# A change to a kernel

A Trainium2 kernel in Tile for eight cores. Each change is traced through the code before it is run; then its result is given, and at the end why.

## The inputs

From the reference program:

~~~python
D_MODEL = 1024
BATCH = 1
SEQ = 1024
DEPTH = 2
D_A = D_MODEL
CONV_W = 3
D_B = D_MODEL
DH_B = 128
G_B = D_B // DH_B
CHUNK = 128
D_C = D_MODEL
DH_C = 64
H_C = D_C // DH_C
QBLK = 128
IN_AB = 4 * D_A + 3 * D_B
IN_C = 4 * D_C
N_EVEN = (DEPTH + 1) // 2
N_ODD = DEPTH // 2
EPS = 1e-6
kernel_name = "hybrid_conv_sgmlp_stickbreak_adaln"
_drawn_inputs = setup_float32
def setup_float32(seed: int = 0) -> dict:
    key = jax.random.key(0)
    ks = jax.random.split(key, 16)
    def nrm(k, shape, scale):
        return jax.random.normal(k, shape, jnp.float32) * scale
    return {
        "x": nrm(ks[0], (BATCH, SEQ, D_MODEL), 1.0),
        "c": nrm(ks[1], (BATCH, D_MODEL), 1.0),
        "ln_g": 1.0 + nrm(ks[2], (DEPTH, D_MODEL), 0.1),
        "ada_w": nrm(ks[3], (DEPTH, D_MODEL, 3 * D_MODEL), D_MODEL ** -0.5),
        "ada_b": nrm(ks[4], (DEPTH, 3 * D_MODEL), 0.1),
        "w_in_ab": nrm(ks[5], (N_EVEN, D_MODEL, IN_AB), D_MODEL ** -0.5),
        "conv_w": nrm(ks[6], (N_EVEN, CONV_W, D_A), CONV_W ** -0.5),
        "sg_norm": 1.0 + nrm(ks[7], (N_EVEN, G_B, DH_B), 0.1),
        "sg_w": nrm(ks[8], (N_EVEN, G_B, CHUNK, CHUNK), CHUNK ** -0.5),
        "sg_b": 1.0 + nrm(ks[9], (N_EVEN, G_B, CHUNK), 0.1),
        "w_out_ab": nrm(ks[10], (N_EVEN, D_A + D_B, D_MODEL), (D_A + D_B) ** -0.5),
        "w_in_c": nrm(ks[11], (N_ODD, D_MODEL, IN_C), D_MODEL ** -0.5),
        "q_norm": 1.0 + nrm(ks[12], (N_ODD, DH_C), 0.1),
        "k_norm": 1.0 + nrm(ks[13], (N_ODD, DH_C), 0.1),
        "w_out_c": nrm(ks[14], (N_ODD, D_C, D_MODEL), D_C ** -0.5),
    }
def setup_float32(seed=0):
    import zlib
    import numpy as np
    out = dict(_drawn_inputs(seed))
    spreads = {}
    factors = {'q_norm': 5.259, 'k_norm': 4.702}
    for name, (base, spread) in spreads.items():
        noise = np.random.default_rng([zlib.crc32(name.encode()), seed]).standard_normal(out[name].shape)
        drawn = base * np.exp(spread * noise) if base else spread * noise
        out[name] = __import__('jax').numpy.asarray(drawn.astype(out[name].dtype))
    for name, factor in factors.items():
        out[name] = (out[name] * factor).astype(out[name].dtype)
    return out
def setup_inputs():
    return {k: jnp.asarray(v).astype(jnp.bfloat16) for k, v in setup_float32(0).items()}
~~~

## The kernel

This version passes the check below.

~~~python
from concourse import bass, mybir
dt = mybir.dt
AF = mybir.ActivationFunctionType
ALU = mybir.AluOpType
ET = mybir.EngineType
BF, FP = dt.bfloat16, dt.float32
S8 = ("core_a", "core_b", "hbm")
GROUPS = [list(range(8))]
EPS = 1e-6
NEG = -60000.0
D = 1024
HT = 512
OT = 64
LNEXP = "natural_log_exp_and_others"
def input_shard_spec():
    return {
        "ada_w": (None, None, S8),
        "ada_b": (None, S8),
        "conv_w": (None, None, S8),
        "sg_norm": (None, S8, None),
        "sg_w": (None, S8, None, None),
        "sg_b": (None, S8, None),
    }
def kernel(tc, ins, outs):
    nc = tc.nc
    out = outs[0]
    pe, act, dve, pool, sp = nc.tensor, nc.scalar, nc.vector, nc.gpsimd, nc.sync
    x = ins["x"][0]
    def after(i, j, sync=True):
        cls = mybir.DependencyClass.Sync if sync else mybir.DependencyClass.NoSync
        tc.add_manual_dep(i.ins, j.ins.name, mybir.DependencyInfo(cls, mybir.DependencyReason.DATA), reason="order")
    with tc.sbuf_pool(name="sb", bufs=1) as sb, tc.sbuf_pool(name="wk", bufs=3) as wk, tc.psum_pool(
        name="ps", bufs=1
    ) as ps, tc.manual_schedule(engines={ET.PE, ET.Activation, ET.DVE, ET.Pool}):
        def pair(name, dtype=FP):
            return ps.tile([128, 2, HT], dtype, name=name, tag="pp", bufs=3)
        def obank(name, shape=(128, HT)):
            return ps.tile(list(shape), FP, name=name, tag="o", bufs=1)
        def misc(shape, dtype, name):
            return ps.tile(shape, dtype, name=name, tag="misc", bufs=1)
        def allgather(dst, src, pat, stream, kw="repeat"):
            with tc.collective(replica_groups=GROUPS, shared_outs=[dst], sems=1, stream=stream) as cc:
                (r,) = cc.sems
                inc = cc.remote_dma_broadcast_einops(dst, src, remote_sem=r, **{kw: pat})
                cc.wait_inc(r, inc, acquire=[dst])
        last = [None]
        def load(dst, src, gate=None):
            i = sp.dma_start(out=dst, in_=src)
            if last[0] is not None:
                after(i, last[0], sync=False)
            if gate is not None:
                after(i, gate)
            last[0] = i
            return i
        rows = sb.tile([35, 128], BF, name="rows")
        act.dma_start(out=rows[0:8, :], in_=ins["c"][0].rearrange("(k p) -> k p", p=128))
        act.dma_start(out=rows[8:24, :], in_=ins["ln_g"].rearrange("l (k p) -> (l k) p", p=128))
        act.dma_start(out=rows[24:30, :], in_=ins["ada_b"].rearrange("l (k p) -> (l k) p", p=128))
        act.dma_start(out=rows[30:33, :], in_=ins["conv_w"][0])
        for i, nm in ((33, "q_norm"), (34, "k_norm")):
            for h in range(2):
                act.dma_start(out=rows[i : i + 1, h * 64 : h * 64 + 64], in_=ins[nm][:, :])
        ada = [sb.tile([128, 8, 384], BF, name=f"ada{l}") for l in range(2)]
        adav = ins["ada_w"].rearrange("l (k p) c -> l p k c", p=128)
        pid = sp.partition_id()
        xo = sb.tile([128, D], BF, name="xo")
        xov = x.rearrange("(c r i) d -> r c i d", c=4, r=8)[bass.ds(pid, 1)]
        for c in range(4):
            load(xo[32 * c : 32 * c + 32, :], xov[:, c, :, :].rearrange("o i d -> (o i) d"))
        load(ada[0][:], adav[0])
        w0 = [sb.tile([128, 8, 128], BF, name=f"w0_{j}", tag=f"w0_{j}") for j in range(7)]
        w0v = ins["w_in_ab"][0].rearrange("(k p) (j r c) -> j p k r c", p=128, j=7, r=8)
        w1 = [sb.tile([128, 8, 128], BF, name=f"w1_{j}") for j in range(4)]
        w1v = ins["w_in_c"][0].rearrange("(k p) (j r c) -> j p k r c", p=128, j=4, r=8)
        def load_slice(w, v, j, gate=None):
            return load(w[j][:], v[j][:, :, bass.ds(pid, 1), :].rearrange("p k o c -> p k (o c)"), gate)
        JB, JC, JX, JZ, JU, JV, JG = range(7)
        QJ, KJ, VJ, ZJ = range(4)
        load_slice(w0, w0v, JZ)
        load_slice(w0, w0v, JG)
        def const(name, v):
            t = sb.tile([128, 128], BF, name=name)
            pool.memset(t[:], v)
            return t
        ones = const("ones", 1.0)
        ident = sb.tile([128, 128], BF, name="ident")
        pool.affine_select(ident[:], ones[:], [[-1, 128]], ALU.is_equal, 0.0, base=0, channel_multiplier=1)
        mhalf = sb.tile([128, 4], FP, name="mhalf")
        pool.memset(mhalf[:], -0.5)
        epst = sb.tile([128, 1], FP, name="epst")
        pool.memset(epst[:], EPS)
        ssq = wk.tile([128, 1], FP, name="ssq")
        junk = wk.tile([128, D], BF, name="junk", tag="b1k", bufs=5)
        act.activation(junk[:], xo[:], AF.Square, accum_out=ssq[:])
        pt = misc([128, 35], BF, "pt")
        pe.transpose(pt[:], rows[:], ident[0:35, 0:35])
        colv = sb.tile([128, 35], FP, name="colv")
        dve.tensor_copy(colv[:], pt[:])
        cact = sb.tile([128, 8], BF, name="cact")
        act.activation(cact[:], colv[:, 0:8], AF.Silu)
        ms = wk.tile([128, 1], FP, name="ms")
        dve.tensor_scalar(ms[:], ssq[:], 1.0 / D, EPS, ALU.mult, ALU.add)
        rs = wk.tile([128, 1], FP, name="rs")
        pool.tensor_tensor(rs[:], ms[:], mhalf[:, 0:1], ALU.pow)
        xhat = wk.tile([128, D], BF, name="xhat", tag="b1k", bufs=5)
        dve.tensor_scalar(xhat[:], xo[:], rs[:], None, ALU.mult)
        px = pair("px", BF)
        pxv = px[:].rearrange("p a b -> p (a b)").rearrange("p (k t) -> p k t", k=8)
        po = pair("po", BF)
        pov = po[:].rearrange("p a b -> p (a b)").rearrange("p (k t) -> p k t", k=8)
        xhT = [sb.tile([128, 8, OT], BF, name=f"xhT{h}") for h in range(2)]
        def mod_matvec(l):
            pm = misc([128, 3], FP, f"pm{l}")
            for b in range(3):
                for k in range(8):
                    pe.matmul(pm[:, b : b + 1], ada[l][:, k, b * 128 : b * 128 + 128], cact[:, k : k + 1], start=k == 0, stop=k == 7)
            mm = sb.tile([128, 3], FP, name=f"modm{l}")
            i = dve.tensor_tensor(mm[:], pm[:], colv[:, 24 + 3 * l : 27 + 3 * l], ALU.add)
            ma = sb.tile([128, 8, 3], FP, name=f"moda{l}")
            allgather(ma[:], mm[:], "R p f -> S p R f", f"mod{l}")
            return ma, i
        def mod_finish(l, ma):
            mv = sb.tile([128, 24], FP, name=f"modv{l}")
            dve.tensor_copy(mv[:], ma[:].rearrange("p r b -> p (r b)"))
            a = sb.tile([128, 8], FP, name=f"a{l}")
            dve.scalar_tensor_tensor(a[:], mv[:, 8:16], 1.0, colv[:, 8 + 8 * l : 16 + 8 * l], ALU.add, ALU.mult)
            return a, mv[:, 0:8], mv[:, 16:24]
        for k in range(8):
            pe.transpose(pxv[:, k, :], xhat[:, k * 128 : k * 128 + 128], ident[:])
        dve.tensor_copy(xhT[0][:], pxv[:, :, 0:OT])
        xg = [sb.tile([128, 8, 8, OT], BF, name=f"xg{h}", tag=f"xg{h}") for h in range(2)]
        act.copy(xhT[1][:], pxv[:, :, OT:128])
        ma0, mm0 = mod_matvec(0)
        for h in range(2):
            allgather(xg[h][:], xhT[h][:], "R p k f -> S p R k f", f"xa{h}")
        for k in range(8):
            pe.transpose(pov[:, k, :], xo[:, k * 128 : k * 128 + 128], ident[:])
        xoT = sb.tile([128, 8, 128], BF, name="xoT")
        act.copy(xoT[:], pov)
        for j in (JC, JX, JV, JB, JU):
            load_slice(w0, w0v, j, mm0)
        sgw = sb.tile([128, 128], BF, name="sgw")
        load(sgw[:], ins["sg_w"][0, 0])
        sgn = sb.tile([1, 128], BF, name="sgn")
        load(sgn[:], ins["sg_norm"][0])
        sgb = sb.tile([1, 128], BF, name="sgb")
        load(sgb[:], ins["sg_b"][0])
        hist = [load(ada[1][:], adav[1])]
        def paced(dst, src):
            hist.append(load(dst, src, hist[-2] if len(hist) > 1 else None))
        wo = [sb.tile([128, 8, D], BF, name=f"wo{i}", tag=f"wo{i}") for i in range(2)]
        wov = ins["w_out_ab"][0].rearrange("(b k p) c -> b p k c", p=128, b=2)
        for b in range(2):
            for i in range(4):
                paced(wo[b][:, 2 * i : 2 * i + 2, :], wov[b][:, 2 * i : 2 * i + 2, :])
        for j in range(4):
            hist.append(load_slice(w1, w1v, j, hist[-2]))
        negones = const("negones", -1.0)
        zeros = const("zeros", 0.0)
        blk = const("blk", 0.0)
        negident = sb.tile([128, 128], BF, name="negident")
        negtri = sb.tile([128, 128], BF, name="negtri")
        maskT = sb.tile([128, 128], BF, name="maskT")
        pool.affine_select(negident[:], negones[:], [[-1, 128]], ALU.is_equal, 0.0, base=0, channel_multiplier=1)
        pool.affine_select(negtri[:], negones[:], [[-1, 128]], ALU.is_gt, 0.0, base=0, channel_multiplier=1)
        pool.affine_select(maskT[:], zeros[:], [[1, 128]], ALU.is_gt, NEG, base=0, channel_multiplier=-1)
        pool.memset(blk[0:64, 0:64], 1.0)
        pool.memset(blk[64:128, 64:128], 1.0)
        pc = sb.tile([128, 2 + D], BF, name="pc")
        pool.memset(pc[:, 0:2], 0.0)
        kz = [sb.tile([128, D], BF, name=f"kz{hd}") for hd in range(2)]
        vp = [sb.tile([128, 8, 128], BF, name=f"vp{hd}") for hd in range(2)]
        for hd in range(2):
            o0 = 64 * (1 - hd)
            pool.memset(kz[hd][o0 : o0 + 64, :], 0.0)
            pool.memset(vp[hd][:, :, o0 : o0 + 64], 0.0)
        gq = sb.tile([128, 1], FP, name="gq")
        dve.tensor_scalar(gq[:], colv[:, 33:34], 0.125, None, ALU.mult)
        gk = colv[:, 34:35]
        a0, shift0, gate0 = mod_finish(0, ma0)
        h0T = [sb.tile([128, 2, 2, HT], BF, name=f"h0T{k}", tag=f"h0T{k}") for k in range(4)]
        def nat(ap):
            return ap.rearrange("p r (c i) -> p c r i", c=2)
        def modulate0(h):
            for k in range(8):
                dst = h0T[k // 2][:, k % 2, h, :].rearrange("p (c r i) -> p c r i", c=2, r=8)
                dve.tensor_scalar(dst, nat(xg[h][:, :, k, :]), a0[:, k : k + 1], shift0[:, k : k + 1], ALU.mult, ALU.add)
        def proj0(h, j, o):
            for k in range(8):
                pe.matmul(o, w0[j][:, k, :], h0T[k // 2][:, k % 2, h, :], start=k == 0, stop=k == 7)
        ym = [sb.tile([128, 8, 2, 2, 32], BF, name=f"ym{h}") for h in range(2)]
        ya = [sb.tile([128, 8, 2, OT], BF, name=f"ya{h}") for h in range(2)]
        def own(ap):
            return ap.rearrange("p (c r i) -> p c r i", c=2, r=8)
        def yview(h, b):
            return ym[h][:, :, b, :, :].rearrange("p r c i -> p c r i")
        def t512(name):
            return wk.tile([128, HT], BF, name=name, tag="t512", bufs=8)
        def gates(h):
            b = pair("zg")
            proj0(h, JZ, b[:, 0, :])
            proj0(h, JG, b[:, 1, :])
            s = wk.tile([128, 2, HT], BF, name="szg", tag="b1k", bufs=5)
            act.activation(s[:], b[:], AF.Silu)
            return s
        def conv(h, s):
            b = pair("cx")
            proj0(h, JC, b[:, 0, :])
            acs = t512("acs")
            act.copy(acs[:], b[:, 0, :])
            proj0(h, JX, b[:, 1, :])
            t0 = 2 + h * HT
            dve.tensor_tensor(pc[:, t0 : t0 + HT], b[:, 1, :], acs[:], ALU.mult)
            c0 = t512("c0")
            dve.tensor_scalar(c0[:], pc[:, t0 : t0 + HT], colv[:, 32:33], None, ALU.mult)
            c1 = t512("c1")
            dve.scalar_tensor_tensor(c1[:], pc[:, t0 - 1 : t0 - 1 + HT], colv[:, 31:32], c0[:], ALU.mult, ALU.add)
            c2 = t512("c2")
            dve.scalar_tensor_tensor(c2[:], pc[:, t0 - 2 : t0 - 2 + HT], colv[:, 30:31], c1[:], ALU.mult, ALU.add)
            c3 = t512("c3")
            dve.tensor_tensor(c3[:], c2[:], s[:, 0, :], ALU.mult)
            return c3
        def vproj(h):
            b = pair("vs")
            for i in range(4):
                for k in range(8):
                    pe.matmul(
                        b[:, 0, i * 128 : i * 128 + 128], h0T[k // 2][:, k % 2, h, i * 128 : i * 128 + 128], w0[JV][:, k, :],
                        start=k == 0, stop=k == 7,
                    )
            vss = wk.tile([128, 4], FP, name="vss")
            for i in range(4):
                vj = wk.tile([128, 128], BF, name="vj")
                act.activation(vj[:], b[:, 0, i * 128 : i * 128 + 128], AF.Square, accum_out=vss[:, i : i + 1])
            vms = wk.tile([128, 4], FP, name="vms")
            dve.tensor_scalar(vms[:], vss[:], 1.0 / 128, EPS, ALU.mult, ALU.add)
            vrs = wk.tile([128, 4], FP, name="vrs")
            pool.tensor_tensor(vrs[:], vms[:], mhalf[:], ALU.pow)
            vn = wk.tile([128, HT], BF, name="vn", bufs=2)
            for i in range(4):
                dve.scalar_tensor_tensor(
                    vn[:, i * 128 : i * 128 + 128], b[:, 0, i * 128 : i * 128 + 128], vrs[:, i : i + 1], nbc[:], ALU.mult, ALU.mult
                )
            return b, vn
        def buproj(h, s, c3):
            b = pair("bu")
            proj0(h, JB, b[:, 0, :])
            dve.tensor_tensor(yview(h, 0), own(b[:, 0, :]), own(c3[:]), ALU.mult)
            proj0(h, JU, b[:, 1, :])
            ub = t512("ub")
            dve.tensor_tensor(ub[:], b[:, 1, :], s[:, 1, :], ALU.mult)
            return ub
        def spatial(h, b, vn, ub):
            for i in range(4):
                o = b[:, 1, i * 128 : i * 128 + 128]
                pe.matmul(o, vn[:, i * 128 : i * 128 + 128], wT[:], start=True, stop=False)
                pe.matmul(o, ones[0:1, :], sgb[:], start=False, stop=True)
            dve.tensor_tensor(yview(h, 1), own(b[:, 1, :]), own(ub[:]), ALU.mult)
            allgather(
                ya[h][:].rearrange("p r b i -> p r (b i)"),
                ym[h][:].rearrange("p r b c i -> p r (b c i)"),
                "R p S f -> S p R f",
                f"y{h}",
                kw="rearrange",
            )
        modulate0(0)
        sA = gates(0)
        pw = misc([128, 128], BF, "pw")
        pe.transpose(pw[:], sgw[:], ident[:])
        wT0 = sb.tile([128, 128], BF, name="wT0")
        dve.tensor_copy(wT0[:], pw[:])
        wT = sb.tile([128, 128], BF, name="wT")
        pool.affine_select(wT[:], wT0[:], [[1, 128]], ALU.is_ge, 0.0, base=0, channel_multiplier=-1)
        pn = misc([128, 128], FP, "pn")
        pe.matmul(pn[:], ones[0:1, :], sgn[:], start=True, stop=True)
        nbc = sb.tile([128, 128], FP, name="nbc")
        dve.tensor_copy(nbc[:], pn[:])
        c3A = conv(0, sA)
        bA, vnA = vproj(0)
        ubA = buproj(0, sA, c3A)
        modulate0(1)
        spatial(0, bA, vnA, ubA)
        ma1, _ = mod_matvec(1)
        sB = gates(1)
        a1, shift1, gate1 = mod_finish(1, ma1)
        c3B = conv(1, sB)
        x1T = [sb.tile([128, 8, OT], FP, name=f"x1T{h}") for h in range(2)]
        xg1 = [sb.tile([128, 8, 8, OT], BF, name=f"xh{h}", tag=f"xg{h}") for h in range(2)]
        def bc(v):
            return v.unsqueeze(2).broadcast_to([128, 8, OT])
        def out0(h):
            b = obank("o0")
            for ct in range(8):
                for k in range(16):
                    pe.matmul(
                        b[:, ct * OT : ct * OT + OT], wo[k // 8][:, k % 8, ct * 128 : ct * 128 + 128], ya[h][:, k % 8, k // 8, :],
                        start=k == 0, stop=k == 15,
                    )
                dve.scalar_tensor_tensor(
                    x1T[h][:, ct, :], b[:, ct * OT : ct * OT + OT], gate0[:, ct : ct + 1], xoT[:, ct, h * OT : h * OT + OT],
                    ALU.mult, ALU.add,
                )
            sq = wk.tile([128, 8, OT], BF, name="sq", tag="o64", bufs=4)
            act.activation(sq[:], x1T[h][:], AF.Square)
            xa = wk.tile([128, 8, OT], FP, name="xa", tag="f1k", bufs=4)
            dve.tensor_tensor(xa[:], x1T[h][:], bc(a1[:]), ALU.mult)
            return sq, xa
        def norm1(h, sq, xa):
            pss = misc([128, OT], FP, "pss")
            for ct in range(8):
                pe.matmul(pss[:], ones[:], sq[:, ct, :], start=ct == 0, stop=ct == 7)
            lnm = wk.tile([128, OT], FP, name="lnm", bufs=2)
            act.activation(lnm[:], pss[:], AF.Ln, bias=epst[:], scale=1.0 / D)
            rstd = wk.tile([128, OT], FP, name="rstd", bufs=2)
            act.activation(rstd[:], lnm[:], AF.Exp, scale=-0.5)
            xr = wk.tile([128, 8, OT], FP, name="xr", tag="f1k", bufs=4)
            dve.tensor_tensor(xr[:], xa[:], rstd[:].unsqueeze(1).broadcast_to([128, 8, OT]), ALU.mult)
            h1 = wk.tile([128, 8, OT], BF, name="h1", tag="o64", bufs=4)
            dve.tensor_tensor(h1[:], xr[:], bc(shift1), ALU.add)
            allgather(xg1[h][:], h1[:], "R p k f -> S p R k f", f"xb{h}")
        qT = [sb.tile([128, HT], BF, name=f"qT{h}") for h in range(2)]
        zT = [sb.tile([128, HT], BF, name=f"zT{h}") for h in range(2)]
        zsp = [sb.tile([128, HT], FP, name=f"zsp{h}") for h in range(2)]
        def proj1(h, j, o):
            for k in range(8):
                pe.matmul(own(o), w1[j][:, k, :], nat(xg1[h][:, :, k, :]), start=k == 0, stop=k == 7)
        def qkproj(h):
            b = pair("qk")
            proj1(h, QJ, b[:, 0, :])
            proj1(h, KJ, b[:, 1, :])
            s = wk.tile([128, 2, HT], BF, name="qsq", tag="b1k", bufs=5)
            act.activation(s[:], b[:], AF.Square)
            return b, s
        def qknorm(h, b, s):
            m = pair("qss")
            for t in range(2):
                pe.matmul(m[:, t, :], blk[:], s[:, t, :], start=True, stop=True)
            l = wk.tile([128, 2, HT], FP, name="qln", tag="f1k", bufs=4)
            act.activation(l[:], m[:], AF.Ln, bias=epst[:], scale=1.0 / 64)
            r = wk.tile([128, 2, HT], FP, name="qrs", tag="f1k", bufs=4)
            act.activation(r[:], l[:], AF.Exp, scale=-0.5)
            dve.scalar_tensor_tensor(qT[h][:], b[:, 0, :], gq[:], r[:, 0, :], ALU.mult, ALU.mult)
            for hd in range(2):
                p0 = 64 * hd
                dve.scalar_tensor_tensor(
                    kz[hd][p0 : p0 + 64, h * HT : h * HT + HT], b[p0 : p0 + 64, 1, :], gk[p0 : p0 + 64, :], r[p0 : p0 + 64, 1, :],
                    ALU.mult, ALU.mult,
                )
        def vzproj(h):
            b = pair("vz")
            proj1(h, VJ, b[:, 0, :])
            vt = t512("vt")
            dve.tensor_copy(vt[:], b[:, 0, :])
            proj1(h, ZJ, b[:, 1, :])
            dve.tensor_copy(zT[h][:], b[:, 1, :])
            return b, vt
        def vtrans(h, vt):
            t = misc([128, HT], BF, "vtp")
            for i in range(4):
                pe.transpose(t[:, i * 128 : i * 128 + 128], vt[:, i * 128 : i * 128 + 128], ident[:])
            tv = t[:].rearrange("p (i c) -> p i c", c=128)
            for hd in range(2):
                dve.tensor_copy(vp[hd][:, 4 * h : 4 * h + 4, 64 * hd : 64 * hd + 64], tv[:, :, 64 * hd : 64 * hd + 64])
        Lb, Gt, St = {}, {}, {}
        def c0f(h, j):
            return max(0, 128 * j - HT * h)
        def score(h, j):
            nb = 4 * (h + 1)
            a = c0f(h, j)
            z = pair("z")
            diag = j >= 4 * h
            for hd in range(2):
                pe.matmul(z[:, hd, a:], kz[hd][:, j * 128 : j * 128 + 128], qT[h][:, a:], start=True, stop=not diag)
                if diag:
                    pe.matmul(z[:, hd, a : a + 128], ident[:], maskT[:], start=False, stop=True)
            L = wk.tile([128, 2, HT], FP, name="L32", tag="f1k", bufs=4)
            act.activation(L[:, :, a:], z[:, :, a:], AF.Softplus)
            tag = f"h0T{j}" if j < 4 else f"lg{j}"
            t = sb.tile([128, 2, 2, HT], BF, name=f"lg{j}", tag=tag)
            lb, g = t[:, 0], t[:, 1]
            pool.tensor_copy(lb[:, :, a:], L[:, :, a:])
            dve.tensor_tensor(g[:, :, a:], L[:, :, a:], z[:, :, a:], ALU.subtract)
            Lb[j], Gt[j] = lb, g
            if j < nb - 1:
                b1, b2 = c0f(h, j + 1), min(HT, c0f(h, j + 2))
                up = Lb[j + 1]
                if j + 1 == nb - 1:
                    St[j] = up
                else:
                    s = sb.tile([128, 2, HT], BF, name=f"ss{j}", tag=f"w0_{j}")
                    if b2 > b1:
                        dve.tensor_copy(s[:, :, b1:b2], up[:, :, b1:b2])
                    dve.tensor_tensor(s[:, :, b2:], up[:, :, b2:], St[j + 1][:, :, b2:], ALU.add)
                    St[j] = s
        def zsoft(h, b):
            act.activation(zsp[h][:], b[:, 1, :], AF.Softplus, scale=-1.0)
        zs = {}
        def zgate(h):
            sig = t512("sig")
            act.activation(sig[:], zsp[h][:], AF.Exp, scale=-1.0)
            t = wk.tile([128, HT], BF, name="zs", bufs=2)
            dve.tensor_tensor(t[:], zT[h][:], sig[:], ALU.mult)
            zs[h] = t
        def weights(h, i, hds):
            I = 4 * h + i
            nj = I + 1
            q = slice(i * 128, i * 128 + 128)
            g = pair("arg")
            gf = g[:].rearrange("p a b -> p (a b)")
            w = wk.tile([128, 2, HT], BF, name="w", tag="b1k", bufs=5)
            wf = w[:].rearrange("p a b -> p (a b)")
            res = []
            for n, hd in enumerate(hds):
                base = n * HT
                for j in range(nj):
                    o = gf[:, base + j * 128 : base + j * 128 + 128]
                    pe.matmul(o, negtri[:], Lb[j][:, hd, q], start=True, stop=False)
                    if j < I:
                        pe.matmul(o, negones[:], St[j][:, hd, q], start=False, stop=False)
                    pe.matmul(o, negident[:], Gt[j][:, hd, q], start=False, stop=True)
                    res.append((hd, j, wf[:, base + j * 128 : base + j * 128 + 128]))
            if len(hds) == 2:
                act.activation(w[:, :, 0 : nj * 128], g[:, :, 0 : nj * 128], AF.Exp)
            else:
                act.activation(wf[:, 0 : nj * 128], gf[:, 0 : nj * 128], AF.Exp)
            return h, i, nj, res
        def values(o, st):
            h, i, nj, res = st
            for hd, j, w in res:
                pe.matmul(
                    o[:, i * 128 : i * 128 + 128], vp[hd][:, j, :], w, start=hd == 0 and j == 0, stop=hd == 1 and j == nj - 1,
                    skip_group_check=True,
                )
        late = {}
        def load_late():
            late["woc"] = woc = sb.tile([128, 8, D], BF, name="woc", tag="wo0")
            late["fa"] = sb.tile([128, 8, D], BF, name="fa", tag="wo1")
            v = ins["w_out_c"][0].rearrange("(k p) c -> p k c", p=128)
            for i in range(4):
                paced(woc[:, 2 * i : 2 * i + 2, :], v[:, 2 * i : 2 * i + 2, :])
        def exchange(o, h, cs):
            n = 32 * len(cs)
            m = sb.tile([128, 8, n], BF, name=f"ozm{cs[0]}")
            g = sb.tile([128, 8, n], BF, name=f"oza{cs[0]}")
            q = slice((cs[0] - 2 * h) * 256, (cs[-1] + 1 - 2 * h) * 256)
            sh = dict(c=len(cs), r=8)
            dve.tensor_tensor(
                m[:].rearrange("p r (c i) -> p c r i", c=len(cs)),
                o[:, q].rearrange("p (c r i) -> p c r i", **sh),
                zs[h][:, q].rearrange("p (c r i) -> p c r i", **sh),
                ALU.mult,
            )
            allgather(g[:], m[:], "R p S f -> S p R f", f"o{cs[0]}", kw="rearrange")
            return g
        def out1(h, cs, g):
            n = 32 * len(cs)
            off = (cs[0] - 2 * h) * 32
            b = pair("o1")[:, 0, :]
            x2 = wk.tile([128, 8, n], BF, name="x2", tag="o64", bufs=4)
            for ct in range(8):
                o = b[:, ct * n : ct * n + n]
                for k in range(8):
                    pe.matmul(o, late["woc"][:, k, ct * 128 : ct * 128 + 128], g[:, k, :], start=k == 0, stop=k == 7)
                dve.scalar_tensor_tensor(x2[:, ct, :], o, gate1[:, ct : ct + 1], x1T[h][:, ct, off : off + n], ALU.mult, ALU.add)
            return x2
        def emit(cs, x2):
            n = 32 * len(cs)
            pf = misc([n, D], BF, "pf")
            for ct in range(8):
                pe.transpose(pf[:, ct * 128 : ct * 128 + 128], x2[:, ct, :], ident[:])
            f = wk.tile([OT, D], BF, name="fin", bufs=2)
            dve.tensor_copy(f[0:n, :], pf[:])
            fa = late["fa"][cs[0] * 32 : cs[0] * 32 + n, :, :]
            allgather(fa, f[0:n, :], "R p f -> S p R f", f"f{cs[0]}")
            for c in cs:
                sp.dma_start(
                    out=out[0, c * 256 : c * 256 + 256, :].rearrange("(r i) d -> i r d", i=32),
                    in_=late["fa"][c * 32 : c * 32 + 32, :, :],
                )
        st0 = out0(0)
        bB, vnB = vproj(1)
        act.preload_act_table_set(LNEXP)
        norm1(0, *st0)
        ubB = buproj(1, sB, c3B)
        spatial(1, bB, vnB, ubB)
        qkA = qkproj(0)
        st1 = out0(1)
        load_late()
        qknorm(0, *qkA)
        norm1(1, *st1)
        bz, vt = vzproj(0)
        for j in (3, 2, 1, 0):
            score(0, j)
            if j == 3:
                vtrans(0, vt)
                zsoft(0, bz)
        qkB = qkproj(1)
        act.preload_act_table_set(LNEXP)
        zgate(0)
        qknorm(1, *qkB)
        oA = obank("oA")
        prev = None
        for i in range(4):
            cur = weights(0, i, (0, 1))
            if prev:
                values(oA, prev)
            prev = cur
        values(oA, prev)
        gA = exchange(oA, 0, (0, 1))
        score(1, 7)
        score(1, 6)
        bz, vt = vzproj(1)
        score(1, 5)
        vtrans(1, vt)
        zsoft(1, bz)
        score(1, 4)
        score(1, 3)
        score(1, 2)
        x2A = out1(0, (0, 1), gA)
        score(1, 1)
        emit((0, 1), x2A)
        score(1, 0)
        act.preload_act_table_set(LNEXP)
        zgate(1)
        oB = obank("oB")
        prev = None
        gB = None
        for i in range(4):
            for hd in range(2):
                cur = weights(1, i, (hd,))
                if prev:
                    values(oB, prev)
                prev = cur
                if (i, hd) == (2, 0):
                    gB = exchange(oB, 1, (2,))
                if (i, hd) == (3, 0):
                    x2B = out1(1, (2,), gB)
                if (i, hd) == (3, 1):
                    emit((2,), x2B)
        values(oB, prev)
        gB = exchange(oB, 1, (3,))
        x2B = out1(1, (3,), gB)
        emit((3,), x2B)
~~~

## The check

Each version is built for the chip and then run in the instruction-level simulator with its race detector on. The run must end, and the outputs must be finite and agree with the reference within bounds. A version can fail by a data race, a semaphore race, a deadlock, NaN or inf, wrong values, a read of memory that it has not written, or a refusal by the build. The simulator fills memory that was never written with NaN and refuses most reads of bytes that still belong to an earlier tile. Tile gives a tile its slot at its first write; tiles of one tag take their slots in the order in which the code first writes them, while other ready work may be reordered; a deadlock over slots is found when the kernel is built.

## Change 1, to the kernel above

~~~diff
--- before.py
+++ after.py
@@ -31,7 +31,7 @@
         tc.add_manual_dep(i.ins, j.ins.name, mybir.DependencyInfo(cls, mybir.DependencyReason.DATA), reason="order")
     with tc.sbuf_pool(name="sb", bufs=1) as sb, tc.sbuf_pool(name="wk", bufs=3) as wk, tc.psum_pool(
         name="ps", bufs=1
-    ) as ps, tc.manual_schedule(engines={ET.PE, ET.Activation, ET.DVE, ET.Pool}):
+    ) as ps, tc.manual_schedule(engines={ET.PE, ET.Activation, ET.DVE}):
         def pair(name, dtype=FP):
             return ps.tile([128, 2, HT], dtype, name=name, tag="pp", bufs=3)
         def obank(name, shape=(128, HT)):
@@ -52,21 +52,17 @@
                 after(i, gate)
             last[0] = i
             return i
-        rows = sb.tile([35, 128], BF, name="rows")
+        rows = sb.tile([30, 128], BF, name="rows")
+        rows2 = sb.tile([5, 128], BF, name="rows2")
         act.dma_start(out=rows[0:8, :], in_=ins["c"][0].rearrange("(k p) -> k p", p=128))
         act.dma_start(out=rows[8:24, :], in_=ins["ln_g"].rearrange("l (k p) -> (l k) p", p=128))
         act.dma_start(out=rows[24:30, :], in_=ins["ada_b"].rearrange("l (k p) -> (l k) p", p=128))
-        act.dma_start(out=rows[30:33, :], in_=ins["conv_w"][0])
-        for i, nm in ((33, "q_norm"), (34, "k_norm")):
-            for h in range(2):
-                act.dma_start(out=rows[i : i + 1, h * 64 : h * 64 + 64], in_=ins[nm][:, :])
         ada = [sb.tile([128, 8, 384], BF, name=f"ada{l}") for l in range(2)]
         adav = ins["ada_w"].rearrange("l (k p) c -> l p k c", p=128)
         pid = sp.partition_id()
         xo = sb.tile([128, D], BF, name="xo")
         xov = x.rearrange("(c r i) d -> r c i d", c=4, r=8)[bass.ds(pid, 1)]
-        for c in range(4):
-            load(xo[32 * c : 32 * c + 32, :], xov[:, c, :, :].rearrange("o i d -> (o i) d"))
+        load(xo[:].rearrange("(c i) d -> c i d", c=4), xov.rearrange("o c i d -> (o c) i d"))
         load(ada[0][:], adav[0])
         w0 = [sb.tile([128, 8, 128], BF, name=f"w0_{j}", tag=f"w0_{j}") for j in range(7)]
         w0v = ins["w_in_ab"][0].rearrange("(k p) (j r c) -> j p k r c", p=128, j=7, r=8)
@@ -92,9 +88,9 @@
         ssq = wk.tile([128, 1], FP, name="ssq")
         junk = wk.tile([128, D], BF, name="junk", tag="b1k", bufs=5)
         act.activation(junk[:], xo[:], AF.Square, accum_out=ssq[:])
-        pt = misc([128, 35], BF, "pt")
-        pe.transpose(pt[:], rows[:], ident[0:35, 0:35])
-        colv = sb.tile([128, 35], FP, name="colv")
+        pt = misc([128, 30], BF, "pt")
+        pe.transpose(pt[:], rows[:], ident[0:30, 0:30])
+        colv = sb.tile([128, 30], FP, name="colv")
         dve.tensor_copy(colv[:], pt[:])
         cact = sb.tile([128, 8], BF, name="cact")
         act.activation(cact[:], colv[:, 0:8], AF.Silu)
@@ -121,24 +117,32 @@
             return ma, i
         def mod_finish(l, ma):
             mv = sb.tile([128, 24], FP, name=f"modv{l}")
-            dve.tensor_copy(mv[:], ma[:].rearrange("p r b -> p (r b)"))
+            i = dve.tensor_copy(mv[:], ma[:].rearrange("p r b -> p (r b)"))
             a = sb.tile([128, 8], FP, name=f"a{l}")
             dve.scalar_tensor_tensor(a[:], mv[:, 8:16], 1.0, colv[:, 8 + 8 * l : 16 + 8 * l], ALU.add, ALU.mult)
-            return a, mv[:, 0:8], mv[:, 16:24]
+            return a, mv[:, 0:8], mv[:, 16:24], i
         for k in range(8):
             pe.transpose(pxv[:, k, :], xhat[:, k * 128 : k * 128 + 128], ident[:])
         dve.tensor_copy(xhT[0][:], pxv[:, :, 0:OT])
         xg = [sb.tile([128, 8, 8, OT], BF, name=f"xg{h}", tag=f"xg{h}") for h in range(2)]
-        act.copy(xhT[1][:], pxv[:, :, OT:128])
         ma0, mm0 = mod_matvec(0)
-        for h in range(2):
-            allgather(xg[h][:], xhT[h][:], "R p k f -> S p R k f", f"xa{h}")
+        allgather(xg[0][:], xhT[0][:], "R p k f -> S p R k f", "xa0")
         for k in range(8):
             pe.transpose(pov[:, k, :], xo[:, k * 128 : k * 128 + 128], ident[:])
         xoT = sb.tile([128, 8, 128], BF, name="xoT")
+        act.copy(xhT[1][:], pxv[:, :, OT:128])
         act.copy(xoT[:], pov)
+        warm = pair("warm")
+        for i in range(10):
+            pe.matmul(warm[:, i % 2, :], ones[:], xhat[:, 0:HT], start=True, stop=True)
+        allgather(xg[1][:], xhT[1][:], "R p k f -> S p R k f", "xa1")
+        a0, shift0, gate0, mv0 = mod_finish(0, ma0)
         for j in (JC, JX, JV, JB, JU):
-            load_slice(w0, w0v, j, mm0)
+            load_slice(w0, w0v, j, mv0)
+        load(rows2[0:3, :], ins["conv_w"][0])
+        for i, nm in ((3, "q_norm"), (4, "k_norm")):
+            for h in range(2):
+                load(rows2[i : i + 1, h * 64 : h * 64 + 64], ins[nm][:, :])
         sgw = sb.tile([128, 128], BF, name="sgw")
         load(sgw[:], ins["sg_w"][0, 0])
         sgn = sb.tile([1, 128], BF, name="sgn")
@@ -174,10 +178,6 @@
             o0 = 64 * (1 - hd)
             pool.memset(kz[hd][o0 : o0 + 64, :], 0.0)
             pool.memset(vp[hd][:, :, o0 : o0 + 64], 0.0)
-        gq = sb.tile([128, 1], FP, name="gq")
-        dve.tensor_scalar(gq[:], colv[:, 33:34], 0.125, None, ALU.mult)
-        gk = colv[:, 34:35]
-        a0, shift0, gate0 = mod_finish(0, ma0)
         h0T = [sb.tile([128, 2, 2, HT], BF, name=f"h0T{k}", tag=f"h0T{k}") for k in range(4)]
         def nat(ap):
             return ap.rearrange("p r (c i) -> p c r i", c=2)
@@ -206,17 +206,17 @@
         def conv(h, s):
             b = pair("cx")
             proj0(h, JC, b[:, 0, :])
+            proj0(h, JX, b[:, 1, :])
             acs = t512("acs")
             act.copy(acs[:], b[:, 0, :])
-            proj0(h, JX, b[:, 1, :])
             t0 = 2 + h * HT
             dve.tensor_tensor(pc[:, t0 : t0 + HT], b[:, 1, :], acs[:], ALU.mult)
             c0 = t512("c0")
-            dve.tensor_scalar(c0[:], pc[:, t0 : t0 + HT], colv[:, 32:33], None, ALU.mult)
+            dve.tensor_scalar(c0[:], pc[:, t0 : t0 + HT], colw[:, 2:3], None, ALU.mult)
             c1 = t512("c1")
-            dve.scalar_tensor_tensor(c1[:], pc[:, t0 - 1 : t0 - 1 + HT], colv[:, 31:32], c0[:], ALU.mult, ALU.add)
+            dve.scalar_tensor_tensor(c1[:], pc[:, t0 - 1 : t0 - 1 + HT], colw[:, 1:2], c0[:], ALU.mult, ALU.add)
             c2 = t512("c2")
-            dve.scalar_tensor_tensor(c2[:], pc[:, t0 - 2 : t0 - 2 + HT], colv[:, 30:31], c1[:], ALU.mult, ALU.add)
+            dve.scalar_tensor_tensor(c2[:], pc[:, t0 - 2 : t0 - 2 + HT], colw[:, 0:1], c1[:], ALU.mult, ALU.add)
             c3 = t512("c3")
             dve.tensor_tensor(c3[:], c2[:], s[:, 0, :], ALU.mult)
             return c3
@@ -245,8 +245,8 @@
         def buproj(h, s, c3):
             b = pair("bu")
             proj0(h, JB, b[:, 0, :])
+            proj0(h, JU, b[:, 1, :])
             dve.tensor_tensor(yview(h, 0), own(b[:, 0, :]), own(c3[:]), ALU.mult)
-            proj0(h, JU, b[:, 1, :])
             ub = t512("ub")
             dve.tensor_tensor(ub[:], b[:, 1, :], s[:, 1, :], ALU.mult)
             return ub
@@ -265,6 +265,13 @@
             )
         modulate0(0)
         sA = gates(0)
+        pt2 = misc([128, 5], BF, "pt2")
+        pe.transpose(pt2[:], rows2[:], ident[0:5, 0:5])
+        colw = sb.tile([128, 5], FP, name="colw")
+        dve.tensor_copy(colw[:], pt2[:])
+        gq = sb.tile([128, 1], FP, name="gq")
+        dve.tensor_scalar(gq[:], colw[:, 3:4], 0.125, None, ALU.mult)
+        gk = colw[:, 4:5]
         pw = misc([128, 128], BF, "pw")
         pe.transpose(pw[:], sgw[:], ident[:])
         wT0 = sb.tile([128, 128], BF, name="wT0")
@@ -282,22 +289,23 @@
         spatial(0, bA, vnA, ubA)
         ma1, _ = mod_matvec(1)
         sB = gates(1)
-        a1, shift1, gate1 = mod_finish(1, ma1)
+        a1, shift1, gate1, _ = mod_finish(1, ma1)
         c3B = conv(1, sB)
         x1T = [sb.tile([128, 8, OT], FP, name=f"x1T{h}") for h in range(2)]
         xg1 = [sb.tile([128, 8, 8, OT], BF, name=f"xh{h}", tag=f"xg{h}") for h in range(2)]
         def bc(v):
             return v.unsqueeze(2).broadcast_to([128, 8, OT])
         def out0(h):
-            b = obank("o0")
+            bs = (obank("o0", (128, 4, OT)), misc([128, 4, OT], FP, "o0b"))
             for ct in range(8):
                 for k in range(16):
                     pe.matmul(
-                        b[:, ct * OT : ct * OT + OT], wo[k // 8][:, k % 8, ct * 128 : ct * 128 + 128], ya[h][:, k % 8, k // 8, :],
+                        bs[ct // 4][:, ct % 4, :], wo[k // 8][:, k % 8, ct * 128 : ct * 128 + 128], ya[h][:, k % 8, k // 8, :],
                         start=k == 0, stop=k == 15,
                     )
+            for ct in range(8):
                 dve.scalar_tensor_tensor(
-                    x1T[h][:, ct, :], b[:, ct * OT : ct * OT + OT], gate0[:, ct : ct + 1], xoT[:, ct, h * OT : h * OT + OT],
+                    x1T[h][:, ct, :], bs[ct // 4][:, ct % 4, :], gate0[:, ct : ct + 1], xoT[:, ct, h * OT : h * OT + OT],
                     ALU.mult, ALU.add,
                 )
             sq = wk.tile([128, 8, OT], BF, name="sq", tag="o64", bufs=4)
@@ -349,9 +357,9 @@
         def vzproj(h):
             b = pair("vz")
             proj1(h, VJ, b[:, 0, :])
+            proj1(h, ZJ, b[:, 1, :])
             vt = t512("vt")
             dve.tensor_copy(vt[:], b[:, 0, :])
-            proj1(h, ZJ, b[:, 1, :])
             dve.tensor_copy(zT[h][:], b[:, 1, :])
             return b, vt
         def vtrans(h, vt):
@@ -455,12 +463,14 @@
         def out1(h, cs, g):
             n = 32 * len(cs)
             off = (cs[0] - 2 * h) * 32
-            b = pair("o1")[:, 0, :]
+            bs = (pair("o1"), misc([128, 4, n], FP, "o1b"))
             x2 = wk.tile([128, 8, n], BF, name="x2", tag="o64", bufs=4)
             for ct in range(8):
-                o = b[:, ct * n : ct * n + n]
+                o = bs[0][:, 0, ct * n : ct * n + n] if ct < 4 else bs[1][:, ct - 4, :]
                 for k in range(8):
                     pe.matmul(o, late["woc"][:, k, ct * 128 : ct * 128 + 128], g[:, k, :], start=k == 0, stop=k == 7)
+            for ct in range(8):
+                o = bs[0][:, 0, ct * n : ct * n + n] if ct < 4 else bs[1][:, ct - 4, :]
                 dve.scalar_tensor_tensor(x2[:, ct, :], o, gate1[:, ct : ct + 1], x1T[h][:, ct, off : off + n], ALU.mult, ALU.add)
             return x2
         def emit(cs, x2):
~~~

### Trace

1. The hunks in order.
   - `ET.Pool` leaves the manual schedule.
   - `rows` shrinks to 30 rows. `rows2` [5,128] takes conv_w, q_norm and k_norm.
   - The four `xo` loads become one DMA, with `xo` viewed as "(c i) d -> c i d".
   - `pt`/`colv` go to 30 columns.
   - `mod_finish` returns its copy, is called earlier, and its copy gates the `w0` loads.
   - `xhT[1]` and gather `xa1` move later, and a `warm` pair (tag `pp`) gets ten matmuls.
   - `rows2` loads join the SP chain.
   - `conv`, `buproj` and `vzproj` issue both projections before the evacuation. `colw` replaces columns 30–34.
   - `pt2` (tag `misc`) is added, with `gq`/`gk` taken from `colw`.
   - `out0` and `out1` split their eight column tiles over two banks, with `misc` as the second.

2. Pool reordering. Does any Pool write now lack an order? The Pool operations include `rs`, `vrs`, `wT`, the `lb` copies and memsets. Each names its operands as tiles, so the tracked dependencies carry the waits. Example: `ident` is written from `ones` and read by `pt`. The two half-memsets of `blk` follow the full `const` through a write-after-write dependency. The `lg{j}` slots are released by PE reads in `weights(0,*)`, which precede `score(1,j)`. Removing the fixed order adds no edge and cannot close a cycle.

3. Columns. `colv[:, 24 + 3*l : 27 + 3*l]` for l=0,1 ends at 30, and `8+8*l : 16+8*l` ends at 24. Both fit 30 columns. `rows` rows 0–7, 8–23 and 24–29 are all loaded. `rows2` rows 0–2 come from conv_w, and rows 3 and 4 get two 64-wide halves each, so all 5×128 elements are written. In `colw`, column 2 replaces 32, 1 replaces 31, 0 replaces 30, 3 is q and 4 is k. `colw` is assigned after `conv`, the function that uses it, but before `conv(0, sA)` is called, and `gq` and `gk` before `qknorm` is called.

4. The transpose `pt2` has five bf16 output columns, an odd count. The PSUM page of the Trainium skill says a last unpaired slot also zeroes the half-word after it. That half-word lies beyond column 4, inside the bank of the only live `misc` tile, so no value is touched.

5. The single `xo` load is `load(xo[:].rearrange("(c i) d -> c i d", c=4), xov.rearrange("o c i d -> (o c) i d"))`. The source has shape [4,32,1024]: c steps 256 rows of x, i steps one row, and the offset is 32·pid rows. Merging `o` into `c` is over a size-1 dimension, so nothing is lost numerically. The values match the old assignment: tile row 32c+i gets x row 256c+32·pid+i.

6. Which partitions does the destination name? `xo` is [128,1024] bf16, row length 1024. The view has dim 0 = [32·1024, 4], dim 1 = [1024, 32] and dim 2 = [1, 1024]. Dim 1 steps a whole partition and is not the leading dimension. Could the first two dims fold into [1024, 128]? By the arithmetic of the destination's steps alone they could, since 32·1024 = 32 × 1024. The source cannot fold the same way, because c steps 256 rows and i one row. No printed line folds the destination.

7. The DMA page of the Trainium skill warns about this form: when a non-leading SBUF dimension steps whole partitions, partitions come from dim 0 only and later steps run inside that partition's row. Tracing that reading: c=0, i=0 fills partition 0, bytes 0–2047 of the tile. c=0, i=1 starts at byte 2048 of partition 0, past the tile. c=0, i=16 starts at byte 32768, and c=0, i=31 ends at byte 65536. c=3, i=31 does likewise in partition 96. Of the 128 rows only partitions 0, 32, 64 and 96 receive their data, and 62 KiB beyond the tile is overwritten in those four.

8. Is there an exemption? The page exempts a destination walked through a shape register. Here the register value `pid` offsets the DRAM source, and the destination is a static tile, so that exemption is not shown to apply. The old code sliced `xo[32*c : 32*c + 32, :]`, with all partition movement in dim 0.

9. What reads it first? `act.activation(junk[:], xo[:], AF.Square, accum_out=ssq[:])` reads all 128 partitions. Partitions 1–31, 33–63, 65–95 and 97–127 have no other writer, so under that addressing the read meets never-written bytes. Were the tool to index flatly across partitions, the data would be right and this step would close; that depends on tool behaviour the lines do not show.

10. `mod_finish(0)` earlier on DVE: does it wait on itself? Its copy needs gather `mod0`. The sender is `mm`, earlier on DVE, fed by `pm0` and `cact`. No later DVE result feeds that gather on any core. SP loads gated on `mv0` block later SP loads only until `mod0` lands, and `mod0` needs none of them. No cycle.

11. `warm`: `px`, `po` and `warm` take the three `pp` slots; 3×2 banks plus `o` and `misc` make eight. Each of the ten matmuls is a whole group on `warm[:, i % 2, :]`, one 512-column bank, reading written `ones` and `xhat`. Nothing reads `warm`, and its slot frees after PE.

12. Projection reorder. In `conv` the banks are b[:,0] and b[:,1]. ACT reads bank 0 after the first eight matmuls while PE writes bank 1. `buproj` and `vzproj` behave alike, and their DVE reads have complete groups.

13. `out0`: ct 0–3 fill `o0` (4×64×4 = 1 KiB, one bank) and ct 4–7 fill `o0b`. Each group of 16 finishes before the next starts, so a cleared bit belongs to no open group. In `misc` order, `pm1` precedes `o0b` and `pss` follows it, with DVE reads between. `out1` with n=64 or 32 puts ct 4–7 in `o1b`, followed by `pf` in `emit`; x2 is evacuated before `pf` is needed. No slot cycle appears.

14. Weighing: the schedule, bank and tag changes all close. The remaining fault is the `xo` destination of steps 6–9, met on every schedule at the first activation if partitions come from dim 0 alone. The likely form is unwritten partitions read, or the write running out of the tile. Flat indexing by the tool would leave the version sound, so the forecast is held with reserve.

Verdict before the run: it reads memory that it has not written, or goes out of bounds (chance of passing: 45 in 100).

### Result

The version read memory that it had not written, or went out of bounds.

~~~text
concourse.bass_interp.WorkerFailure: Worker process crashed during simulation: 1 (exit code 1), 2 (exit code 1), 3 (exit code 1), 4 (exit code 1), 5 (exit code 1), 6 (exit code 1), 7 (exit code 1), 8 (exit code 1)
Worker 1 raised ValueError: xo_114: access pattern [[32768, 4], [1, 32768]] at element offset 0, with 2-byte elements, spans bytes [0, 65536) of each partition, counted from the tensor's first byte there, but the tensor's bytes there are [0, 2048). On trn2 a run past the end does not wrap into the next partition: it lands on whatever is allocated after the tensor in the same one. Keep the access inside the tensor, or allocate one tensor that covers the whole range
(The other workers' errors are in this exception's `raised`, and on stderr.)
~~~

## Trying a fix

Steps 6 and 7 found it. The message's pattern [[32768, 4], [1, 32768]] on xo is the view "(c i) d -> c i d": c steps 32768 elements, and i and d run 65536 bytes along one partition that holds 2048. Each block of 32 rows needs its partitions in dim 0, as separate slices give.

~~~diff
--- before.py
+++ after.py
@@ -63,5 +63,6 @@
         xo = sb.tile([128, D], BF, name="xo")
         xov = x.rearrange("(c r i) d -> r c i d", c=4, r=8)[bass.ds(pid, 1)]
-        load(xo[:].rearrange("(c i) d -> c i d", c=4), xov.rearrange("o c i d -> (o c) i d"))
+        for c in range(4):
+            load(xo[32 * c : 32 * c + 32, :], xov[:, c, :, :].rearrange("o i d -> (o i) d"))
         load(ada[0][:], adav[0])
         w0 = [sb.tile([128, 8, 128], BF, name=f"w0_{j}", tag=f"w0_{j}") for j in range(7)]
~~~

Each of the four slices names 32 partitions of 2048 bytes in dim 0, so together they write all 128 rows before the Square reads xo. The SP chain gains three links and no gate. What could still show is a fault that the crash hid: the free Pool order, the warm pair as third pp slot, or misc shared by o0b, o1b, pss and pf. Steps 10 to 13 hold on recounting, so a pass is likely. Chance of passing: 87 in 100.

The patched version passed the check.

The pass confirms that the four slices cure the refused access and that nothing else in the change fails this check; the version was not run on a chip. No hunk was tested alone, so the run does not single out the free Pool order, the warm pair or the shared `misc` bank. The patch gives up the merged `xo` load, one DMA in place of four, and keeps the rest. No other printed load splits the partitions of its SBUF side.

## Why change 1 failed

In a DMA whose SBUF side is a static pattern, as here, only dim 0 selects partitions; later steps stay inside the partition that it names. The rule is in the message and in the Trainium skill's DMA page. Before the change, `xo[32 * c : 32 * c + 32, :]` kept all partition movement in dim 0. The page, measured on trn2, says such a pattern builds, runs and mis-addresses into unrelated SBUF bytes; this kernel's effect there is not run.

The trace in hindsight. The forecast was right, and steps 6 and 7 decided it. Steps 9 and 14 placed the fault at the first activation, where by step 9 the read "meets never-written bytes". The check in fact refused the load's own pattern; step 14 had named both forms as likely.

The result settles the doubt in steps 9 and 14 about flat indexing by the tool: it bounds the run per partition.

The patched version keeps the other changes and passed, so steps 10 to 13, which found no fault in them, hold under this check.

To carry over. When the SBUF side of a DMA, source or destination, is a rearranged view, as when DMAs into partition slices are merged into one, check that only dim 0 of the view steps partitions; a split such as "(c i) d -> c i d" on the SBUF side makes the inner part run along one partition.
